# A change to a kernel

A Trainium2 kernel in raw Bass. Each change is traced through the code before it is run; then its result is given, and at the end why.

## The inputs

From the reference program:

~~~python
D_MODEL = 1024
BATCH = 1
SEQ = 512
DEPTH = 1
PLE_DIM = 256
D_MIX = D_MODEL
W_GRP = D_MIX // 4
N_HEADS_GRP = 4
HEAD_DIM = W_GRP // N_HEADS_GRP
GMLP_CHUNK = 128
RGLRU_CONV = 4
RGLRU_C = 8.0
HGRN_CHUNK = 64
POOL_WINDOWS = (2, 4, 8, 16)
D_FF = 2816
FFN_CONV = 3
EPS = 1e-6
COLS_A = 2 * W_GRP
COLS_B = 2 * W_GRP
COLS_C = 4 * W_GRP
COLS_D = W_GRP
OFF_B = COLS_A
OFF_C = OFF_B + COLS_B
OFF_D = OFF_C + COLS_C
D_PROJ = OFF_D + COLS_D
DEPTH_2 = 2
HEAD_DIM_2 = 64
ATTN_Q_HEADS = 8
ATTN_KV_HEADS = 2
ATTN_GROUP = ATTN_Q_HEADS // ATTN_KV_HEADS
ATTN_WIDTH = ATTN_Q_HEADS * HEAD_DIM_2
ATTN_KV_WIDTH = ATTN_KV_HEADS * HEAD_DIM_2
WINDOW = 128
ATTN_BLOCK = 128
RWKV_HEADS = 8
RWKV_WIDTH = RWKV_HEADS * HEAD_DIM_2
DECAY_LORA = 64
ICLR_LORA = 64
GATE_LORA = 128
RWKV_SIZES = (RWKV_WIDTH, RWKV_WIDTH, RWKV_WIDTH, DECAY_LORA, ICLR_LORA, GATE_LORA)
RWKV_COLS = sum(RWKV_SIZES)
RWKV_LN_EPS = 64e-5
RET_HEADS = 8
RET_WIDTH = RET_HEADS * HEAD_DIM_2
RET_CHUNK = 128
def setup_inputs(seed=0):
    out = dict(first_inputs(seed))
    for name, value in second_inputs(seed + 1).items():
        if name != "x":
            out[name + "_2"] = value
    return out
def setup_inputs(seed=0):
    import zlib
    import numpy as np
    out = dict(_drawn_inputs(seed))
    spreads = {}
    factors = {'a_ln_g': 8.0,
     'a_ln_b': 7.787,
     'b_ba': 8.0,
     'b_bx': 8.0,
     'c_norm_g': 5.286,
     'norm2_g': 2.71,
     'norm3_g': 26.327,
     'attn_q_norm_g_2': 8.0,
     'attn_k_norm_g_2': 8.0,
     'attn_sinks_2': 147.906,
     'rwkv_w2_2': 8.0,
     'rwkv_a0_2': 3.614,
     'rwkv_k_k_2': 7.183,
     'rwkv_k_a_2': 5.912,
     'rwkv_lnx_g_2': 6.065,
     'rwkv_lnx_b_2': 5.984,
     'norm2_g_2': 2.706}
    for name, (base, spread) in spreads.items():
        noise = np.random.default_rng([zlib.crc32(name.encode()), seed]).standard_normal(out[name].shape)
        drawn = base * np.exp(spread * noise) if base else spread * noise
        out[name] = jnp.asarray(drawn.astype(out[name].dtype))
    for name, factor in factors.items():
        out[name] = (out[name] * factor).astype(out[name].dtype)
    return out
~~~

## The kernel

This version passes the check below. Parts that the changes do not touch are left out, as marked.

~~~python
from contextlib import ExitStack
import numpy as np
import concourse.bass as bass
from concourse import mybir
F32, F32R, U32 = mybir.dt.float32, mybir.dt.float32r, mybir.dt.uint32
ACT, ALU = mybir.ActivationFunctionType, mybir.AluOpType
AX = mybir.AxisListType
P = 128
T = 512
NT = T // P
D = 1024
DC = D // P
LAYERS = 2
HD = 64
CH = 64
FFC = 2816 // P
# ... lines 17 to 20 left out
B1_IN, X_OUT, O_PAIRS, PE_PAIRS = 9, 4, 24, 8
# ... lines 22 to 28 left out
U_CW, U_CB, U_BA, U_BX, U_LAM, U_CN, U_DS, U_FW, U_FB = 0, 8, 10, 12, 14, 16, 18, 20, 20 + 3 * 2 * FFC
U_N = U_FB + 2 * FFC
def shape_constants():
# ... lines 32 to 41 left out
    inv = (1.0 / (np.float32(10000.0) ** (np.arange(half, dtype=np.float32) * np.float32(2.0) / np.float32(HD)))).astype(np.float32)
# ... lines 43 to 58 left out
    lev = [(i[:, None] // (2 * m) == i[None, :] // (2 * m)) & (i[:, None] % (2 * m) < m) & (i[None, :] % (2 * m) >= m)
           for m in (1, 2, 4, 8, 16, 32, 64)]
# ... lines 61 to 63 left out
    c["reset128"] = np.tile((t % P != 0) * 1.0, (P, 1))
# ... lines 65 to 80 left out
def build(nc, dram, out):
    ctx = ExitStack()
    with ctx:
# ... lines 84 to 99 left out
        K = {}
# ... lines 101 to 106 left out
        y_hi, _ = place("y_hi", (DC, T), F32R)
        y_lo, _ = place("y_lo", (DC, T), F32R)
        m1 = {}
# ... lines 110 to 116 stand in the diff
        sml, _ = place("sml", (64,))
        assert at[0] <= 229376, at[0]
# ... lines 119 to 182 left out
        bank = [ctx.enter_context(nc.psum_tensor(f"bank{s}", [P, T], F32)) for s in range(6)]
# ... lines 184 to 190 left out
        acc_free = [sem(f"acc_free{s}") for s in range(2)]
# ... lines 192 to 194 left out
        y_ready, x_in, squared = sem("y_ready"), [sem(f"x_in{c}") for c in range(DC)], sem("squared")
        h_pre, h_act = sem("h_pre"), sem("h_act")
        x_ready, hi_ready = sem("x_ready"), sem("hi_ready")
# ... lines 198 to 204 stand in the diff
            "z", "lora_in", "wa", "sig", "kks", "L", "exp", "nrm_in", "nrm", "rn", "root", "kh", "ops", "tr", "tok",
            "sc", "scev", "g1", "tl", "y", "yi", "g", "xt", "gev", "w", "wev", "au", "auev", "tq", "tev", "qev", "dd", "y0", "st",
            "yo", "gd", "ysq", "yvar", "yroot", "gate", "done")}
        s3 = {n: sem("rt_" + n) for n in (
            "z", "sw", "vT", "rot", "sc", "st", "ktr", "kz", "vt", "o", "rev", "osb", "osum", "root", "silu", "done")}
# ... lines 210 to 215 left out
        def mid(ap, n):
            return ap.unsqueeze(1).to_broadcast([ap.shape[0], n, ap.shape[1]])
        def r3(ap, k):
            return ap.rearrange("p (a b) -> p a b", a=k)
# ... lines 220 to 277 left out
        def _(pool):
            for s in range(2):
                pool.sem_inc(w_split[s], 1)
            def high_part(s, I, n):
# ... lines 282 to 284 left out
                nc.gpsimd.tensor_scalar(w_hi[:, s, 0:n], raw[:, s, 0:n], 1.0, 0.0, ALU.mult, ALU.add).then_inc(w_half[s], 1)
            def low_part(s, I, n):
# ... lines 287 to 289 left out
                nc.gpsimd.tensor_tensor(w_lo[:, s, 0:n], raw[:, s, 0:n], bits(w_hi[:, s, 0:n]),
                                        ALU.subtract).then_inc(w_split[s], 1)
            def split_pair(widths, I):
                for s in range(2):
                    high_part(s, I, widths[s] * P)
                    low_part(s, I, widths[s] * P)
# ... lines 296 to 303 left out
            split(B1_IN, (DC, DC), 0)
            tt = nc.gpsimd.tensor_tensor
            pool.wait_ge(s1["free"], 1)
            for j in range(2):
                lj = m1["td"][:, j, 0:T].rearrange("p (n t) -> p n t", n=NT)
# ... lines 309 to 315 stand in the diff
            pool.sem_inc(s1["kh"], 1)
# ... lines 317 to 323 stand in the diff
            for b in (A, B):
                nc.gpsimd.memset(b[:, :, 0:16], 0.0)
            def kept(dst, src):
                nc.gpsimd.tensor_scalar(dst, src, 1.0, 0.0, ALU.mult, ALU.add)
            def double(dst, src, w, rows, j):
                tt(dst[rows, j, 16:16 + T], src[rows, j, 16:16 + T], src[rows, j, 16 - w:16 - w + T], ALU.add)
            top, low, both = slice(0, HD), slice(HD, P), slice(0, P)
            kept(A[:, :, 16:], z[:, 12:14, :])
            pool.drain()
# ... lines 333 to 339 stand in the diff
            double(A, B, 2, low, 0)
            pool.drain()
# ... lines 342 to 347 stand in the diff
            double(A, B, 8, low, 1)
            pool.drain()
            tt(A[:, :, 16:], A[:, :, 16:], K["invcnt"][:], ALU.mult)
            pool.drain()
            tt(z[:, 12:14, :], A[:, :, 16:], z[:, 12:14, :], ALU.subtract)
# ... lines 353 to 358 left out
            with pool.Fori(0, LAYERS) as l:
# ... lines 360 to 362 left out
                for j in range(4):
# ... lines 364 to 380 left out
                    pool.wait_ge(s2["st"], l * 28 + 7 * j + 1)
# ... lines 382 to 392 left out
        def _(pe):
# ... lines 394 to 398 left out
            def slot(s, I, a, chunks, early=False):
                hi, lo = a
                if early:
                    pe.wait_ge(w_half[s], I + 1)
                else:
                    pe.wait_ge(w_split[s], I + 2)
                pe.wait_ge(acc_free[s], I + 1)
                pe.sem_inc(pe_turn, 1)
                n = len(chunks)
                for m, v in ((0, hi), (0, lo), (1, hi)):
                    w = (w_hi, w_lo)[m]
                    if early and m == 1:
                        pe.wait_ge(w_split[s], I + 2)
                        pe.sem_inc(pe_turn, 1)
                    for k, c in enumerate(chunks):
                        last = mm(acc[s][:], w[:, s, k * P:(k + 1) * P], v[:, c, :], v is hi and m == 0 and k == 0, m == 1 and k == n - 1)
                    if v is lo:
                        last.then_inc(hi_done[s], 1)
                last.then_inc(slot_done[s], 1)
            def late(s, I, a, chunks, ready, count, order=None):
                pe.wait_ge(w_split[s], I + 2)
                pe.wait_ge(acc_free[s], I + 1)
# ... lines 421 to 441 left out
            def hid_slots(I, n, count, ahead=0):
# ... lines 443 to 445 left out
                else:
                    pe.wait_ge(w_split[0], I + 2)
                    pe.wait_ge(acc_free[0], I + 1)
# ... lines 449 to 452 left out
                    pe.wait_ge(acc_free[1], I + 1)
# ... lines 454 to 464 left out
            def slots(pairs, I0, a, chunks):
                with pe.Fori(0, pairs) as i:
                    for s in range(2):
                        slot(s, I0 + i, a, chunks)
            xg, hid, yy, em = (xg_hi, xg_lo), (hid_hi, hid_lo), (y_hi, y_lo), (emb_hi, emb_lo)
            y1, y2, four = (y1_hi, y1_lo), (y2_hi, y2_lo), range(4)
            full = range(DC)
# ... lines 472 to 490 left out
            def pair(i):
                for s in range(2):
                    slot(s, i, xg, full)
            def transposed(b, src):
# ... lines 495 to 498 left out
                last.then_inc(s1["vT"], 1)
            pair(1)
            pair(2)
            pe.wait_ge(first_in, load_wait * len(FIRST))
            pe.wait_ge(s1["conv"], 1)
            for k, name in enumerate(("wa", "wx")):
                for j in range(2):
# ... lines 506 to 514 stand in the diff
            vtok = z[:, 14:16, :].rearrange("p a b -> p (a b)").rearrange("p (n c) -> p n c", n=NT)
            for j in range(2):
                for n in range(NT):
                    for p in range(2):
                        h = 2 * j + p
                        last = mm(bank[j][p * HD:(p + 1) * HD, n * P:(n + 1) * P], vtok[:, n, h * HD:(h + 1) * HD],
# ... lines 521 to 527 stand in the diff
                pe.wait_ge(s1["qk"], lev + 1)
                for half in range(2):
# ... lines 530 to 533 left out
                    elif count == 0:
                        pe.wait_ge(s1["gel"], 1)
# ... lines 536 to 544 left out
                    count += 1
                if lev == 0:
# ... lines 547 to 553 stand in the diff
                    for n in range(NT - 1):
                        for j in range(2):
# ... lines 556 to 566 stand in the diff
                        for j in range(2):
# ... lines 568 to 573 stand in the diff
                for n in range(1, NT):
                    sl = slice(n * P, (n + 1) * P)
                    mm(bank[4 + j][:, sl], states(n - 1)[:, j * P:(j + 1) * P], z[:, 14 + j, sl], n == 1, False, True)
# ... lines 577 to 584 left out
                last.then_inc(s1["os"], 1)
            pe.wait_ge(s1["pool"], 1)
# ... lines 587 to 595 stand in the diff
            slots(X_OUT - 1, B1_IN + X_OUT + 1, yy, rest)
            I = feed_forward(B1_IN + 2 * X_OUT, 0, DC, 2, 10)
            late(0, I, xg, full, xg_ready, 2 * DC)
            stats(3)
            slot(1, I, em, range(2))
# ... lines 601 to 604 left out
            with pe.Fori(0, LAYERS) as l:
# ... lines 606 to 609 left out
                def part(s, I, lo, hi):
                    for k in range(lo, hi):
                        if k == 0:
                            pe.wait_ge(w_half[s], I + 1)
                            pe.sem_inc(pe_turn, 1)
                            pe.wait_ge(acc_free[s], I + 1)
# ... lines 616 to 835 left out
                def values(n):
# ... lines 837 to 841 left out
                    last.then_inc(s3["vT"], 1)
# ... lines 843 to 940 left out
        def _(dve):
            v = nc.vector
            for s in range(2):
                dve.sem_inc(acc_free[s], 1)
            def tt(o, a, b, op=ALU.mult):
                return v.tensor_tensor(o, a, b, op)
            def done(s, I):
                dve.wait_ge(slot_done[s], I + 2)
            def splitted(hi, lo, src):
                v.tensor_copy(hi, src)
                dve.drain()
                return tt(lo, src, bits(hi), ALU.subtract)
# ... lines 953 to 959 left out
            def add_to_x(I0, rounds=None, final=False):
                def low_half(j):
                    dve.wait_ge(hi_ready, rounds + j + 1)
                    tt(sumsq[:], sumsq[:], bank[2 + j % 2][:], ALU.add)
                    tt(xg_lo[:, j, :], bank[j % 2][:], bits(xg_hi[:, j, :]), ALU.subtract).then_inc(xg_ready, 1)
                if rounds is not None:
                    v.memset(sumsq[:], 0.0)
                for j in range(DC):
                    done(j % 2, I0 + j // 2)
                    tt(x[:, j, :], x[:, j, :], acc[j % 2][:], ALU.add).then_inc(acc_free[j % 2], 1)
# ... lines 970 to 979 left out
            def scaled(s, I, dst):
                done(s, I)
                return tt(dst, acc[s][:], rstd[:])
            def hidden(j, gate, val, h=None):
# ... lines 984 to 986 left out
                splitted(hid_hi[:, j, :], hid_lo[:, j, :], h).then_inc(hid_ready, 1)
            def swiglu(I, pre0, rounds):
                for k, n in enumerate(PARTS):
                    with dve.Fori(0, n) as i:
                        scaled(0, I + i, ffn["t"][:]).then_inc(acc_free[0], 1)
                        dve.drain()
                        dve.sem_inc(h_pre, 1)
                        scaled(1, I + i, ffn["sq"][:]).then_inc(acc_free[1], 1)
# ... lines 995 to 1008 left out
            for c in range(DC):
                dve.wait_ge(hi_ready, c + 1)
                v.scalar_tensor_tensor(xg_lo[:, c, :], x[:, c, :], K["gains"][:, G_N1, c:c + 1], bits(xg_hi[:, c, :]),
                                       ALU.mult, ALU.subtract).then_inc(xg_ready, 1)
                tt(sumsq[:], sumsq[:], bank[c % 4][:], ALU.add)
                dve.drain()
                dve.sem_inc(squared, 1)
            norm_end(1)
# ... lines 1017 to 1028 stand in the diff
            def col(k):
                return vec[:, k:k + 1]
            for j in range(2):
                v.tensor_copy(m1["td"][:, j, 16:], z[:, 2 + j, :])
            dve.drain()
            for j in range(2):
                v.tensor_scalar(m1["ta"][:, j, :], m1["td"][:, j, 16:16 + T], col(U_CW + 4 * j + 3), col(U_CB + j), ALU.mult, ALU.add)
            dve.drain()
            for k in range(3):
                for j in range(2):
# ... lines 1039 to 1044 stand in the diff
            v.tensor_scalar(lp[1], lam, -1.0, None, ALU.mult)
            dve.drain()
# ... lines 1047 to 1053 stand in the diff
            dve.drain()
            v.reciprocal(lp[3], lp[3])
            dve.drain()
# ... lines 1057 to 1061 left out
            for k in range(17, 0, -2):
                tt(lp[5], lp[5], lp[4])
                dve.drain()
                v.tensor_scalar(lp[5], lp[5], 1.0 / k, None, ALU.add)
                dve.drain()
            tt(lp[5], lp[5], lp[3])
            dve.drain()
# ... lines 1069 to 1147 stand in the diff
                        o, a, b = (t.rearrange("p j (b s m) -> p (j b) s m", s=2, m=m)[:, :, second, :] for t in (o, a, b))
                    tt(o, a, b)
# ... lines 1150 to 1157 left out
            def added(tiles):
                if 0 in tiles:
                    dve.wait_ge(s1["kv"], 1)
                    ms(z[:, 8:10, :])
                    dve.drain()
                for n in tiles:
                    for j in range(2):
                        for p in range(2):
                            r, c = slice(p * HD, (p + 1) * HD), slice(j * P + p * HD, j * P + (p + 1) * HD)
                            new = bank[4 + n // 2][r, (n % 2) * 2 * P + c.start:(n % 2) * 2 * P + c.stop]
                            if n == 0:
                                v.tensor_copy(states(n)[r, c], new)
                            else:
                                v.scalar_tensor_tensor(states(n)[r, c], states(n - 1)[r, c], sml[r, 56 + 4 * j + n:57 + 4 * j + n], new,
                                                       ALU.mult, ALU.add)
                    dve.drain()
                    dve.sem_inc(s1["st"], 1)
            def partial(i):
                for s in range(2):
# ... lines 1177 to 1209 stand in the diff
                dve.wait_ge(s1["os"], j + 1)
                v.tensor_copy(m1["tb"][:, j, :], bank[4 + j][:])
                dve.drain()
                tt(m1["ta"][:, j, :], m1["tb"][:, j, :], m1["tb"][:, j, :])
# ... lines 1214 to 1216 left out
            for j in range(2):
                v.tensor_scalar(m1["tg"][:, j, :], bank[2 + j][:], col(U_DS + j), None, ALU.mult)
# ... lines 1219 to 1224 stand in the diff
            for j in range(2):
                v.scalar_tensor_tensor(m1["tb"][:, j, :], m1["tb"][:, j, :], col(U_CN + j), z[:, 10 + j, :], ALU.mult, ALU.mult)
            dve.drain()
            for j in range(2):
                splitted(y_hi[:, 4 + j, :], y_lo[:, 4 + j, :], m1["tb"][:, j, :]).then_inc(y_ready, 1)
# ... lines 1230 to 1236 left out
            for k, n in enumerate(PARTS):
# ... lines 1238 to 1241 left out
                with dve.Fori(0, n) as i:
                    c = i + sum(PARTS[:k])
                    for s in range(2):
# ... lines 1245 to 1247 left out
                        scaled(s, I + i, pad[:, 2:]).then_inc(acc_free[s], 1)
# ... lines 1249 to 1266 left out
            def embedding_gate(j):
                scaled(0, I + j, ffn["t"][:]).then_inc(acc_free[0], 1)
                dve.drain()
                dve.sem_inc(h_pre, 1)
            def embedding(j):
                dve.wait_ge(h_act, FFC + j + 1)
                done(1, I + j)
                tt(bank[1][:], acc[1][:], ffn["act"][:]).then_inc(acc_free[1], 1)
# ... lines 1275 to 1282 left out
            def low_half(c, count):
                dve.wait_ge(hi_ready, 3 * DC + count)
                v.scalar_tensor_tensor(xg_lo[:, c, :], x[:, c, :], K["gains"][:, G_L, c:c + 1], bits(xg_hi[:, c, :]),
                                       ALU.mult, ALU.subtract).then_inc(xg_ready, 1)
# ... lines 1287 to 1308 left out
            with dve.Fori(0, LAYERS) as l:
# ... lines 1310 to 1316 left out
                def shifted(i, s, j):
                    h, zj = bank[2 + s], z_rw[:, j, :]
                    scaled(s, I + i, h[:]).then_inc(acc_free[s], 1)
# ... lines 1320 to 1333 left out
                def decays(j, step):
                    zr, zk = z_rw[:, j, :], z_rw[:, 4 + j, :]
                    if step == 1:
                        after("sig", j, 1, 1)
                        dve.sem_inc(dve_turn, 1)
                        v.tensor_tensor_scan(Lr, K["reset64"][:], eM, 0.0, ALU.mult, ALU.add)
                        dve.drain()
                    elif step == 2:
                        tt(eM, Lr, eM, ALU.subtract)
                        v.tensor_scalar(rw["end"][:], in_chunks(Lr)[:, :, CH - 1], -DECAY, None, ALU.mult)
                        say("L")
                    elif step == 4:
                        after("sig", j, 1, 1)
                        dve.sem_inc(dve_turn, 1)
                        v.tensor_scalar(kp, ra, -1.0, pcol(V_KA + j, 1), ALU.add, ALU.mult)
                        dve.drain()
                    elif step == 5:
                        v.scalar_tensor_tensor(kp, kp, 1.0, zk, ALU.add, ALU.mult)
                        dve.drain()
                    elif step == 6:
                        v.scalar_tensor_tensor(bon, zr, pcol(V_RK + j, 1), kp, ALU.mult, ALU.mult)
                        say("nrm_in")
# ... lines 1356 to 1390 left out
                def rwkv_pair(j):
                    F = I + 2 * j
                    def take(s, k):
                        scaled(s, F + k, z_rt[:, 4 * j + 2 * k + s, :]).then_inc(acc_free[s], 1)
# ... lines 1395 to 1502 left out
                for i in range(AT_PAIRS):
                    for s in range(2):
                        scaled(s, I + i, z_at[:, 2 * i + s, :]).then_inc(acc_free[s], 1)
# ... lines 1506 to 1518 left out
                def gate(i, first):
                    scaled(0, first + i, ffn["t"][:]).then_inc(acc_free[0], 1)
                    dve.drain()
                    dve.sem_inc(o_gate, 1)
                def branch(i, first, dst):
                    dve.wait_ge(o_sig, l * O_PAIRS + i + 1)
                    done(1, first + i)
                    tt(dst, acc[1][:], ffn["act"][:]).then_inc(acc_free[1], 1)
# ... lines 1527 to 1640 left out
                with dve.Fori(0, DC) as j:
# ... lines 1642 to 1645 left out
                    splitted(hid_hi[:, j, :], hid_lo[:, j, :], ffn["h"][:]).then_inc(hid_ready, 1)
# ... lines 1647 to 1655 left out
        def _(act):
            def fn(o, i, f, **kw):
                return nc.scalar.activation(o, i, f, **kw)
# ... lines 1659 to 1665 left out
            LOG_EXP, EXP_TANH, SIGMOID, SILU, GELU, SQRT = (
                "natural_log_exp_and_others", "exp_and_others", "sigmoid_and_others", "silu_and_others",
                "gelu_apprx_tanh_and_others", "sqrt_and_others")
            def table(name):
                nc.scalar.preload_act_table_set(name)
# ... lines 1671 to 1676 left out
            def high_halves(added, gain):
                table(LOG_EXP)
                for j in range(DC):
                    act.wait_ge(x_ready, added + j + 1)
# ... lines 1681 to 1702 left out
            vec = K["vec1"]
            lp = [sml[:, 8 + 2 * k:10 + 2 * k] for k in range(8)]
            act.wait_ge(s1["la"], 1)
            fn(lp[2], lp[1], ACT.Exp).then_inc(s1["ea"], 1)
            table(GELU)
            act.wait_ge(s1["z"], 2)
            fn(z[:, 4:6, :], z[:, 4:6, :], ACT.Gelu_apprx_tanh).then_inc(s1["act1"], 1)
            table(SIGMOID)
            act.wait_ge(s1["ri"], 1)
# ... lines 1712 to 1776 stand in the diff
                m = 1 << lev
                for half in range(2):
                    act.wait_ge(s1["sc"], 2 * lev + half + 1)
                    for p in range(2):
# ... lines 1781 to 1789 stand in the diff
                fn(m1["ta"][:, j, :], bank[j][:], ACT.Ln, scale=1.0 / HD, bias=K["eps"][:, 0:1])
            act.drain()
            fn(m1["ta"][:], m1["ta"][:], ACT.Exp, scale=-0.5).then_inc(s1["o"], 1)
# ... lines 1793 to 1798 left out
            def finished(j):
# ... lines 1800 to 1802 left out
                fn(x[:, j, :], x[:, j, :], ACT.Identity, scale=K["gains"][:, G_FIN, j:j + 1]).then_inc(hi_ready, 1)
            def high_half(c):
                fn(xg_hi[:, c, :], x[:, c, :], ACT.Identity, scale=K["gains"][:, G_L, c:c + 1]).then_inc(hi_ready, 1)
            for j in range(PE_PAIRS):
                act.wait_ge(h_pre, FFC + j + 1)
                fn(ffn["act"][:], ffn["t"][:], ACT.Sigmoid).then_inc(h_act, 1)
# ... lines 1809 to 1820 left out
            with act.Fori(0, LAYERS) as l:
# ... lines 1822 to 1826 left out
                fn(z_rw[:, 13, :], z_rw[:, 13, :], ACT.Sigmoid).then_inc(s2["lora_in"], 1)
# ... lines 1828 to 1833 left out
                def sigmoids(j):
                    after("wa", j, 1, 1)
                    fn(rw["eM"][:], bank[0][:], ACT.Sigmoid, bias=vcol(V_W0 + j))
                    fn(rw["a"][:], bank[5][:], ACT.Sigmoid, bias=vcol(V_A0 + j)).then_inc(s2["sig"], 1)
                def keys(j):
                    fn(rw["kk"][:], z_rw[:, 4 + j, :], ACT.Identity, scale=vcol(V_KK + j))
                    fn(rw["sq"][:], z_rw[:, 4 + j, :], ACT.Square, scale=vcol(V_KK + j)).then_inc(s2["kks"], 1)
# ... lines 1841 to 1867 left out
                def rwkv_pair(j):
                    if j > 0:
                        read_out(j - 1)
                    fn(rw["AR"][:, :, 1, :], r3(rw["Lr"][:], NT), ACT.Exp, scale=-DECAY).then_inc(s2["exp"], 1)
# ... lines 1872 to 1877 left out
                    fn(rw["tokK"][:].rearrange("p n e -> p (n e)"), bank[5][:], ACT.Copy).then_inc(s2["tok"], 1)
# ... lines 1879 to 1906 left out
                    fn(rw["AU"][:, 0].rearrange("p n s t -> p (n s t)"), bank[0][:], ACT.Copy).then_inc(s2["auev"], 1)
# ... lines 1908 to 1926 left out
                def gate_sigmoid(i):
                    act.wait_ge(o_gate, l * O_PAIRS + i + 1)
                    act.sem_inc(act_turn, 1)
                    fn(ffn["act"][:], ffn["t"][:], ACT.Sigmoid).then_inc(o_sig, 1)
# ... lines 1931 to 1942 left out
                fn(z_at[:, 5, :], bank[5][:], ACT.Copy).then_inc(s4["root"], 1)
# ... lines 1944 to 1949 left out
                for n in range(NT):
                    after(s3, "vT", n)
                    fn(rt["vt"][:], bank[5][:], ACT.Copy).then_inc(s3["vt"], 1)
                    if n > 0:
                        after(s3, "done", n - 1)
                    fn(rt["gs"][:], tile_of(z_rt, 8, 4, n), ACT.Silu).then_inc(s3["silu"], 1)
# ... lines 1956 to 1959 left out
                    rsqrt(rt["sq"][:], r3(bank[4][:], 4), HD, 0).then_inc(s3["root"], 1)
# ... lines 1961 to 2004 left out
def slots(w, order=None):
    k, n = w.shape[0] // P, w.shape[1] // P
    s = w.reshape(k, P, n, P).transpose(2, 1, 0, 3)
    if order is not None:
        s = s[np.asarray(order)]
    return np.ascontiguousarray(s).reshape(-1, 2, P, k * P)
# ... lines 2011 to 2020 left out
def lay_out(a):
# ... lines 2022 to 2025 left out
    g = [f["norm1_g"], f["norm2_g"], f["norm3_g"], a["final_g"]]
    for l in range(LAYERS):
# ... lines 2028 to 2034 stand in the diff
    def ffn(name, up, down):
        pairs, at = slots(up, both), 0
# ... lines 2037 to 2043 left out
    conv = f["ffn_conv_w"].reshape(3, 2, FFC, P).transpose(3, 2, 1, 0).reshape(P, -1)
# ... lines 2045 to 2056 left out
    for l in range(LAYERS):
        w = {k[:-2]: v[l] for k, v in a.items() if k.endswith("_2")}
        s = slots(w["w_in"]).reshape(-1, P, DC * P)
        def take(order):
            return s[np.asarray(order)].reshape(-1, 2, P, DC * P)
# ... lines 2062 to 2097 left out
~~~

## The check

Each version is built for the chip and then run in the instruction-level simulator with its race detector on. The run must end, and the outputs must be finite and agree with the reference within bounds. A version can fail by a data race, a semaphore race, a deadlock, NaN or inf, wrong values, a read of memory that it has not written, or a refusal by the build. The simulator fills memory that was never written with NaN and refuses most reads of bytes that still belong to an earlier tile.

## Change 1, to the kernel above

~~~diff
--- before.py
+++ after.py
@@ -110,7 +110,7 @@
         for name, shape in (("ta", (2, T)), ("tb", (2, T)), ("tc", (2, T)), ("td", (2, T + 16)), ("te", (2, T)), ("tf", (2, T)),
                             ("tg", (2, T)), ("th", (2, T))):
             m1[name], _ = place("m1_" + name, shape)
-        KH_LEV, KV_LEV = 2, 4
+        KH_LEV, KV_LEV = 4, 5
         def states(n):
             return z[:, 8 + n // 2, (n % 2) * 2 * P:(n % 2 + 1) * 2 * P]
         att, _ = place("att", (2, 2, 4, P))
@@ -198,7 +198,7 @@
         x_final, stored = sem("x_final"), sem("stored")
         pool_turn, act_turn, pe_turn, dve_turn = sem("pool_turn"), sem("act_turn"), sem("pe_turn"), sem("dve_turn")
         s1 = {n: sem("b1_" + n) for n in (
-            "z", "vT", "iev", "act1", "vn", "wm", "sv", "conv", "ri", "sig", "la", "ea", "mlt", "scan", "hx", "hl", "lf", "lv",
+            "z", "vT", "iev", "act1", "vn", "wm", "sv", "conv", "ri", "sig", "la", "ea", "mlt", "scan", "hx", "rh", "hl", "qs", "lv",
             "ex", "qk", "sc", "scev", "sca", "free", "ed", "edx", "kh", "qe", "khT", "khv", "o", "kv", "st", "on", "os", "osq", "pool", "dwy", "sqr",
             "gel", "sil")}
         s2 = {n: sem("rw_" + n) for n in (
@@ -309,7 +309,6 @@
                 tt(z[:, 8 + j, :].rearrange("p (n t) -> p n t", n=NT), lj[:, :, P - 1:P].to_broadcast([P, NT, P]), lj, ALU.subtract)
             pool.drain()
             pool.sem_inc(s1["ed"], 1)
-            split_pair((4, 4), B1_IN)
             pool.wait_ge(s1["edx"], 1)
             tt(z[:, 8:10, :], z[:, 8:10, :], m1["te"][:], ALU.mult)
             pool.drain()
@@ -317,7 +316,7 @@
             tt(z[:, 14:16, :], z[:, 14:16, :], z[:, 6:8, :], ALU.mult)
             pool.drain()
             pool.sem_inc(s1["qe"], 1)
-            split_pair((4, 4), B1_IN + 1)
+            split_pair((4, 4), B1_IN)
             A, B = (z[:, s:s + 3, :].rearrange("p (s t) c -> p s (t c)", s=1)[:, 0, 0:2 * (T + 16)].rearrange("p (j c) -> p j c", j=2)
                     for s in (3, 0))
             pool.wait_ge(s1["z"], 9)
@@ -333,7 +332,7 @@
             double(B, A, 1, both, 0)
             pool.drain()
             double(B, A, 1, both, 1)
-            split_pair((4, 4), B1_IN + 2)
+            split_pair((4, 4), B1_IN + 1)
             pool.drain()
             kept(A[top, 0, 16:], B[top, 0, 16:])
             pool.drain()
@@ -342,6 +341,7 @@
             double(A, B, 2, both, 1)
             pool.drain()
             double(B, A, 4, both, 1)
+            split_pair((4, 4), B1_IN + 2)
             pool.drain()
             kept(A[top, 1, 16:], B[top, 1, 16:])
             pool.drain()
@@ -506,9 +506,10 @@
                     last = mm(bank[2 + 2 * k + j][:], K[name][:, j, :], m1["ta"][:, j, :], True, True)
             last.then_inc(s1["ri"], 1)
             pair(3)
-            pe.wait_ge(s1["z"], 3)
+            slot(0, 4, xg, full)
+            pe.wait_ge(s1["z"], 4)
             transposed(0, m1["tg"])
-            pair(4)
+            slot(1, 4, xg, full)
             pair(5)
             pe.wait_ge(s1["vn"], 1)
             pe.wait_ge(s1["wm"], 1)
@@ -521,7 +522,6 @@
                                   K["ws"][:, h, :], True, True)
             last.then_inc(s1["sv"], 1)
             pair(6)
-            pair(7)
             itok = z[:, 16:18, :].rearrange("p (s t) c -> p s (t c)", s=1)[:, 0, :].rearrange("p (n c) -> p n c", n=NT)
             count = 0
             for lev in range(8):
@@ -547,7 +547,8 @@
                     pe.wait_ge(s1["z"], 7)
                     pe.wait_ge(s1["sig"], 1)
                     transposed(4, m1["th"])
-                    pair(8)
+                if lev < 4:
+                    slot(lev % 2, 7 + lev // 2, xg, full)
                 if lev == KH_LEV:
                     pe.wait_ge(s1["kh"], 1)
                     pe.wait_ge(s1["iev"], 1)
@@ -556,11 +557,6 @@
                             o = bank[4 + n // 2][:, (2 * (n % 2) + j) * P:(2 * (n % 2) + j + 1) * P]
                             last = nc.tensor.transpose(o, z[:, 8 + j, n * P:(n + 1) * P], K["ident"][:])
                     last.then_inc(s1["khT"], 1)
-                if 2 <= lev < 6:
-                    if lev == 2:
-                        pe.wait_ge(y_ready, 4)
-                    for s in range(2):
-                        slot(s, B1_IN + lev - 2, yy, four)
                 if lev == KV_LEV:
                     pe.wait_ge(s1["khv"], 1)
                     for n in range(NT - 1):
@@ -568,6 +564,11 @@
                             last = mm(bank[4 + n // 2][:, (2 * (n % 2) + j) * P:(2 * (n % 2) + j + 1) * P], states(n)[:, j * P:(j + 1) * P],
                                       itok[:, n, j * P:(j + 1) * P], True, True)
                     last.then_inc(s1["kv"], 1)
+                if 4 <= lev < 7:
+                    if lev == 4:
+                        pe.wait_ge(y_ready, 4)
+                    for s in range(2):
+                        slot(s, B1_IN + lev - 4, yy, four)
             pe.wait_ge(s1["st"], NT - 1)
             pe.wait_ge(s1["qe"], 1)
             for j in range(2):
@@ -587,9 +588,11 @@
             for j in range(2):
                 last = mm(bank[2 + j][:], K["dw"][:, j, :], z[:, 12 + j, :], True, True)
             last.then_inc(s1["dwy"], 1)
+            slot(0, B1_IN + 3, yy, four)
             for j in range(2):
                 pe.wait_ge(s1["osq"], j + 1)
                 head_sums(bank[j][:], m1["ta"][:, j, :]).then_inc(s1["on"], 1)
+            slot(1, B1_IN + 3, yy, four)
             rest = range(4, DC)
             late(0, B1_IN + X_OUT, yy, rest, y_ready, 4, (2, 3, 0, 1))
             slot(1, B1_IN + X_OUT, yy, rest)
@@ -1017,12 +1020,13 @@
             ms(m1["td"][:])
             ms(att[:])
             dve.wait_ge(first_in, load_wait * len(FIRST))
-            def take(i, dst):
-                for s in range(2):
-                    scaled(s, i, dst[:, s, :]).then_inc(acc_free[s], 1)
-                dve.drain()
-                dve.sem_inc(s1["z"], 1)
-            take(0, z[:, 2:4, :])
+            def take(i, s, dst):
+                scaled(s, i, dst[:, s, :]).then_inc(acc_free[s], 1)
+                if s == 1:
+                    dve.drain()
+                    dve.sem_inc(s1["z"], 1)
+            for s in range(2):
+                take(0, s, z[:, 2:4, :])
             vtok = z[:, 14:16, :].rearrange("p (s t) c -> p s (t c)", s=1)[:, 0, :].rearrange("p (n c) -> p n c", n=NT)
             itok = z[:, 16:18, :].rearrange("p (s t) c -> p s (t c)", s=1)[:, 0, :].rearrange("p (n c) -> p n c", n=NT)
             vec = K["vec1"]
@@ -1039,6 +1043,8 @@
                     v.scalar_tensor_tensor(m1["ta"][:, j, :], m1["td"][:, j, 13 + k:13 + k + T], col(U_CW + 4 * j + k),
                                            m1["ta"][:, j, :], ALU.mult, ALU.add)
                 dve.drain()
+                if k == 0:
+                    take(1, 0, z[:, 4:6, :])
             dve.sem_inc(s1["conv"], 1)
             lam, lp = vec[:, U_LAM:U_LAM + 2], [sml[:, 8 + 2 * k:10 + 2 * k] for k in range(8)]
             v.tensor_scalar(lp[0], lam, -1.0, 0.0, ALU.mult, ALU.max)
@@ -1047,7 +1053,7 @@
             tt(lp[1], lp[1], lam, ALU.min)
             dve.drain()
             dve.sem_inc(s1["la"], 1)
-            take(1, z[:, 4:6, :])
+            take(1, 1, z[:, 4:6, :])
             tt(K["ws"][:], K["ws"][:], mid(K["causal"][:], 4)).then_inc(s1["wm"], 1)
             dve.wait_ge(s1["ea"], 1)
             v.tensor_scalar(lp[3], lp[2], 2.0, None, ALU.add)
@@ -1069,79 +1075,33 @@
             v.scalar_tensor_tensor(lp[0], lp[5], 2.0, lp[0], ALU.mult, ALU.add)
             dve.drain()
             v.tensor_scalar(lp[0], lp[0], 8.0, None, ALU.mult)
-            take(2, m1["tg"])
+            zf = z[:, 8:10, :]
+            for s in range(2):
+                take(2, s, zf)
             dve.wait_ge(s1["sig"], 1)
             for j in range(2):
                 v.tensor_scalar(z[:, 2 + j, :], z[:, 2 + j, :], lp[0][:, j:j + 1], None, ALU.mult)
-            tt(m1["ta"][:], m1["ta"][:], m1["te"][:])
+            tt(m1["ta"][:], m1["ta"][:], z[:, 16:18, :])
             dve.drain()
             dve.sem_inc(s1["mlt"], 1)
-            take(3, z[:, 0:2, :])
-            dve.wait_ge(s1["act1"], 2)
-            st = sml[:, 24:48].rearrange("p (n c) -> p n c", n=NT)
-            ag = sml[:, 48:56].rearrange("p (n c) -> p n c", n=NT)
-            for n in range(NT):
-                v.bn_stats(st[:, n, :], vtok[:, n, :])
-            dve.drain()
-            for n in range(NT):
-                v.bn_aggr(ag[:, n, :], st[:, n, :])
-            dve.drain()
-            dve.sem_inc(s1["lv"], 1)
-            take(4, z[:, 8:10, :])
-            dve.wait_ge(s1["scan"], 1)
-            tt(m1["tb"][:], m1["tb"][:], m1["td"][:, :, 0:T])
-            dve.drain()
-            dve.sem_inc(s1["hx"], 1)
-            dve.wait_ge(s1["sqr"], 1)
-            for n in range(NT):
-                v.tensor_scalar(vtok[:, n, :], vtok[:, n, :], ag[:, n, 0:1], sml[:, n:n + 1], ALU.subtract, ALU.mult)
-            dve.drain()
-            tt(vtok, vtok, mid(K["lng"][:], NT))
-            dve.drain()
-            tt(vtok, vtok, mid(K["lnb"][:], NT), ALU.add)
-            dve.drain()
-            dve.sem_inc(s1["vn"], 1)
-            zf = z[:, 8:10, :]
-            v.scalar_tensor_tensor(m1["tf"][:], zf, -1.0, zf, ALU.mult, ALU.min)
-            dve.drain()
-            dve.sem_inc(s1["lf"], 1)
-            dve.wait_ge(s1["hl"], 1)
-            tt(m1["ta"][:], m1["ta"][:], m1["tb"][:])
-            dve.drain()
-            for j in range(2):
-                v.tensor_tensor_scan(m1["tb"][:, j, :], m1["tc"][:, j, :], m1["ta"][:, j, :], 0.0, ALU.mult, ALU.add)
-            dve.drain()
-            tt(m1["tb"][:], m1["tb"][:], z[:, 4:6, :])
-            dve.drain()
-            splitted(y_hi[:, 2, :], y_lo[:, 2, :], m1["tb"][:, 0, :])
-            take(5, z[:, 6:8, :])
-            splitted(y_hi[:, 3, :], y_lo[:, 3, :], m1["tb"][:, 1, :])
+            take(3, 0, m1["tg"])
             dve.wait_ge(s1["sil"], 1)
-            v.scalar_tensor_tensor(m1["ta"][:], zf, 0.0, m1["tf"][:], ALU.min, ALU.subtract)
-            dve.drain()
+            v.scalar_tensor_tensor(m1["th"][:], zf, 0.0, m1["tf"][:], ALU.min, ALU.subtract)
+            take(3, 1, m1["tg"])
             lf = m1["td"][:, :, 0:T]
             for j in range(2):
-                v.tensor_tensor_scan(lf[:, j, :], K["reset128"][:], m1["ta"][:, j, :], 0.0, ALU.mult, ALU.add)
-            dve.wait_ge(s1["act1"], 3)
-            dve.wait_ge(s1["sv"], 1)
-            for j in range(2):
-                tt(r3(m1["tg"][:, j, :], NT), r3(bank[j][:], NT), mid(K["bs"][:, j, :], NT), ALU.add)
-            dve.drain()
-            dve.sem_inc(s1["gel"], 1)
-            for j in range(2):
-                tt(m1["tg"][:, j, :], m1["tg"][:, j, :], z[:, j, :])
-            dve.drain()
+                v.tensor_tensor_scan(lf[:, j, :], K["reset128"][:], m1["th"][:, j, :], 0.0, ALU.mult, ALU.add)
             dve.drain()
             dve.sem_inc(s1["free"], 1)
             def decays(lev):
-                m, e = 1 << lev, m1[("ta", "tf")[lev % 2]]
+                m, e = 1 << lev, m1[("tf", "ta")[lev % 2]]
                 for j in range(2):
                     lj = lf[:, j, :].rearrange("p (b m) -> p b m", m=2 * m)
                     tt(e[:, j, :].rearrange("p (b m) -> p b m", m=2 * m), lj, lj[:, :, m - 1:m].to_broadcast([P, T // (2 * m), 2 * m]), ALU.subtract)
                 dve.drain()
                 dve.sem_inc(s1["ex"], 1)
             def decayed(lev):
-                m, e, k = 1 << lev, m1[("ta", "tf")[lev % 2]], lev % 2
+                m, e, k = 1 << lev, m1[("tf", "ta")[lev % 2]], lev % 2
                 for second, dst, src in ((1, ("tb", "tg")[k], z[:, 6:8, :]), (0, ("tc", "th")[k], m1["te"][:])):
                     o, a, b = m1[dst][:], e[:], src
                     if lev >= 2:
@@ -1177,33 +1137,79 @@
                     done(s, B1_IN + i)
                     tt(x[:, 2 * i + s, :], x[:, 2 * i + s, :], acc[s][:], ALU.add).then_inc(acc_free[s], 1)
             decays(0)
-            take(6, m1["th"])
+            take(4, 0, z[:, 0:2, :])
+            dve.wait_ge(s1["scan"], 1)
+            tt(m1["tb"][:], m1["tb"][:], z[:, 16:18, :])
+            dve.drain()
+            dve.sem_inc(s1["hx"], 1)
+            dve.wait_ge(s1["act1"], 2)
+            st = sml[:, 24:48].rearrange("p (n c) -> p n c", n=NT)
+            ag = sml[:, 48:56].rearrange("p (n c) -> p n c", n=NT)
+            for n in range(NT):
+                v.bn_stats(st[:, n, :], vtok[:, n, :])
+            dve.drain()
+            for n in range(NT):
+                v.bn_aggr(ag[:, n, :], st[:, n, :])
+            dve.drain()
+            dve.sem_inc(s1["lv"], 1)
+            take(4, 1, z[:, 0:2, :])
+            dve.wait_ge(s1["sqr"], 1)
+            for n in range(NT):
+                v.tensor_scalar(vtok[:, n, :], vtok[:, n, :], ag[:, n, 0:1], sml[:, n:n + 1], ALU.subtract, ALU.mult)
+            dve.drain()
+            tt(vtok, vtok, mid(K["lng"][:], NT))
+            dve.drain()
+            tt(vtok, vtok, mid(K["lnb"][:], NT), ALU.add)
+            dve.drain()
+            dve.sem_inc(s1["vn"], 1)
+            take(5, 0, z[:, 6:8, :])
+            dve.wait_ge(s1["rh"], 1)
+            tt(m1["ta"][:], m1["ta"][:], m1["tb"][:])
+            dve.drain()
+            for j in range(2):
+                v.tensor_tensor_scan(m1["tb"][:, j, :], m1["tc"][:, j, :], m1["ta"][:, j, :], 0.0, ALU.mult, ALU.add)
+            dve.drain()
             decays(1)
+            take(5, 1, z[:, 6:8, :])
+            tt(m1["tb"][:], m1["tb"][:], z[:, 4:6, :])
+            dve.drain()
+            for j in range(2):
+                splitted(y_hi[:, 2 + j, :], y_lo[:, 2 + j, :], m1["tb"][:, j, :])
+            dve.wait_ge(s1["act1"], 3)
+            dve.wait_ge(s1["sv"], 1)
+            for j in range(2):
+                tt(r3(m1["tg"][:, j, :], NT), r3(bank[j][:], NT), mid(K["bs"][:, j, :], NT), ALU.add)
+            dve.drain()
+            dve.sem_inc(s1["gel"], 1)
+            tt(z[:, 0:2, :], m1["tg"][:], z[:, 0:2, :])
+            dve.drain()
+            take(6, 0, m1["th"])
+            dve.wait_ge(s1["qs"], 1)
             for lev in range(7):
-                dve.wait_ge(s1["hl"], lev + 2)
+                dve.wait_ge(s1["hl"], lev + 1)
                 if lev == 1:
                     dve.wait_ge(s1["vT"], 2)
                 decayed(lev)
-                dve.sem_inc(s1["qk"], 1)
-                if lev == 0:
-                    for j in range(2):
-                        splitted(y_hi[:, j, :], y_lo[:, j, :], m1["tg"][:, j, :])
-                    dve.drain()
-                    dve.sem_inc(y_ready, 4)
-                    take(7, z[:, 10:12, :])
-                if lev == 2:
-                    take(8, z[:, 12:14, :])
+                dve.sem_inc(s1["qk"], 2 if lev == 6 else 1)
                 if 0 < lev < 6:
                     chosen(lev - 1)
-                    decays(lev + 1)
-                if 2 < lev < 6:
-                    partial(lev - 3)
-                if lev == KV_LEV + 1:
-                    added(range(1))
-                if lev == KV_LEV + 2:
-                    added(range(1, NT - 1))
-            dve.sem_inc(s1["qk"], 1)
-            partial(3)
+                if lev == 0:
+                    take(6, 1, m1["th"])
+                if lev < 5:
+                    decays(lev + 2)
+                if lev in (1, 2):
+                    j = lev - 1
+                    splitted(y_hi[:, j, :], y_lo[:, j, :], z[:, j, :])
+                    dve.drain()
+                    dve.sem_inc(y_ready, 2)
+                    take(7, j, z[:, 10:12, :])
+                if lev in (3, 4):
+                    take(8, lev - 3, z[:, 12:14, :])
+                if lev == 5:
+                    partial(0)
+            added(range(NT - 1))
+            partial(1)
+            partial(2)
             dve.wait_ge(s1["sca"], 4)
             chosen(7)
             for j in range(2):
@@ -1219,6 +1225,7 @@
             dve.drain()
             for j in range(2):
                 splitted(y_hi[:, 6 + j, :], y_lo[:, 6 + j, :], m1["tg"][:, j, :]).then_inc(y_ready, 1)
+            partial(3)
             dve.wait_ge(s1["o"], 1)
             tt(m1["tb"][:], m1["tb"][:], m1["ta"][:])
             dve.drain()
@@ -1712,65 +1719,75 @@
             for j in range(2):
                 fn(z[:, 2 + j, :], bank[2 + j][:], ACT.Sigmoid, bias=vec[:, U_BA + j:U_BA + j + 1])
             for j in range(2):
-                last = fn(m1["te"][:, j, :], bank[4 + j][:], ACT.Sigmoid, bias=vec[:, U_BX + j:U_BX + j + 1])
+                last = fn(z[:, 16 + j, :], bank[4 + j][:], ACT.Sigmoid, bias=vec[:, U_BX + j:U_BX + j + 1])
             last.then_inc(s1["sig"], 1)
-            table(GELU)
-            act.wait_ge(s1["vT"], 1)
-            for b in range(2):
-                last = fn(z[:, 14 + b, :], bank[b][:], ACT.Gelu_apprx_tanh)
-            last.then_inc(s1["act1"], 1)
-            act.wait_ge(s1["z"], 4)
-            fn(z[:, 0:2, :], z[:, 0:2, :], ACT.Gelu_apprx_tanh).then_inc(s1["act1"], 1)
+            act.wait_ge(s1["z"], 3)
+            fn(m1["te"][:], z[:, 8:10, :], ACT.Sigmoid, scale=-1.0)
+            table(LOG_EXP)
+            fn(m1["tf"][:], z[:, 8:10, :], ACT.Abs)
+            act.drain()
+            fn(m1["tf"][:], m1["tf"][:], ACT.Exp, scale=-1.0)
+            act.drain()
+            fn(m1["tf"][:], m1["tf"][:], ACT.Ln, bias=1.0).then_inc(s1["sil"], 1)
             table(EXP_TANH)
             act.wait_ge(s1["mlt"], 1)
             fn(m1["tc"][:], z[:, 2:4, :], ACT.Exp, scale=-1.0)
             fn(m1["tb"][:], z[:, 2:4, :], ACT.Tanh)
             table(LOG_EXP)
             act.drain()
-            inv = m1["td"][:, :, 0:T]
+            inv = z[:, 16:18, :]
             fn(inv, m1["tb"][:], ACT.Ln, bias=1.0)
             act.drain()
             fn(inv, inv, ACT.Exp, scale=-1.0).then_inc(s1["scan"], 1)
+            def decay(lev):
+                act.wait_ge(s1["ex"], lev + 1)
+                e = m1[("tf", "ta")[lev % 2]]
+                fn(e[:], e[:], ACT.Abs)
+                act.drain()
+                fn(e[:], e[:], ACT.Exp, scale=-1.0).then_inc(s1["hl"], 1)
+            decay(0)
+            table(GELU)
+            act.wait_ge(s1["vT"], 1)
+            for b in range(2):
+                last = fn(z[:, 14 + b, :], bank[b][:], ACT.Gelu_apprx_tanh)
+            last.then_inc(s1["act1"], 1)
+            table(LOG_EXP)
             act.wait_ge(s1["lv"], 1)
             ag = sml[:, 48:56].rearrange("p (n c) -> p n c", n=NT)
             rsqrt(sml[:, 0:4], ag[:, :, 1], 1, 0).then_inc(s1["sqr"], 1)
             table(SQRT)
             act.wait_ge(s1["hx"], 1)
-            fn(m1["tb"][:], m1["tb"][:], ACT.Sqrt, scale=2.0).then_inc(s1["hl"], 1)
-            table(SIGMOID)
-            act.wait_ge(s1["lf"], 1)
-            fn(m1["te"][:], z[:, 8:10, :], ACT.Sigmoid, scale=-1.0)
-            table(LOG_EXP)
-            fn(m1["tf"][:], m1["tf"][:], ACT.Exp)
-            act.drain()
-            fn(m1["tf"][:], m1["tf"][:], ACT.Ln, bias=1.0).then_inc(s1["sil"], 1)
+            fn(m1["tb"][:], m1["tb"][:], ACT.Sqrt, scale=2.0).then_inc(s1["rh"], 1)
+            table(GELU)
+            act.wait_ge(s1["z"], 5)
+            fn(z[:, 0:2, :], z[:, 0:2, :], ACT.Gelu_apprx_tanh).then_inc(s1["act1"], 1)
             table(SILU)
             act.wait_ge(s1["z"], 6)
-            fn(z[:, 6:8, :], z[:, 6:8, :], ACT.Silu)
+            fn(z[:, 6:8, :], z[:, 6:8, :], ACT.Silu).then_inc(s1["qs"], 1)
             table(LOG_EXP)
-            for lev in range(7):
-                act.wait_ge(s1["ex"], lev + 1)
-                e = m1[("ta", "tf")[lev % 2]]
-                fn(e[:], e[:], ACT.Abs)
-                act.drain()
-                fn(e[:], e[:], ACT.Exp, scale=-1.0).then_inc(s1["hl"], 1)
-                if lev == 0:
-                    act.wait_ge(s1["vT"], 2)
-                    for b in range(2):
-                        last = fn(z[:, 16 + b, :], bank[4 + b][:], ACT.Copy)
-                    last.then_inc(s1["iev"], 1)
-                if lev == 1:
-                    act.wait_ge(s1["ed"], 1)
-                    fn(z[:, 8:10, :], z[:, 8:10, :], ACT.Exp)
-                    fn(z[:, 14:16, :], m1["td"][:, :, 0:T], ACT.Exp)
-                    for j in range(2):
-                        last = fn(sml[:, 56 + 4 * j:60 + 4 * j], r3(m1["td"][:, j, 0:T], NT)[:, :, P - 1], ACT.Exp)
-                    last.then_inc(s1["edx"], 1)
-                if lev == KH_LEV + 1:
-                    act.wait_ge(s1["khT"], 1)
-                    for n in range(NT - 1):
-                        last = fn(states(n), bank[4 + n // 2][:, (n % 2) * 2 * P:(n % 2 + 1) * 2 * P], ACT.Copy)
-                    last.then_inc(s1["khv"], 1)
+            decay(1)
+            decay(2)
+            act.wait_ge(s1["vT"], 2)
+            for b in range(2):
+                last = fn(z[:, 16 + b, :], bank[4 + b][:], ACT.Copy)
+            last.then_inc(s1["iev"], 1)
+            decay(3)
+            decay(4)
+            act.wait_ge(s1["ed"], 1)
+            fn(z[:, 8:10, :], z[:, 8:10, :], ACT.Exp)
+            fn(z[:, 14:16, :], m1["td"][:, :, 0:T], ACT.Exp)
+            for j in range(2):
+                last = fn(sml[:, 56 + 4 * j:60 + 4 * j], r3(m1["td"][:, j, 0:T], NT)[:, :, P - 1], ACT.Exp)
+            last.then_inc(s1["edx"], 1)
+            decay(5)
+            decay(6)
+            act.wait_ge(s1["khT"], 1)
+            for n in range(NT - 1):
+                last = fn(states(n), bank[4 + n // 2][:, (n % 2) * 2 * P:(n % 2 + 1) * 2 * P], ACT.Copy)
+            last.then_inc(s1["khv"], 1)
+            table(SILU)
+            act.wait_ge(s1["z"], 8)
+            fn(z[:, 10:12, :], z[:, 10:12, :], ACT.Silu)
             for lev in (5, 6):
                 if lev == 5:
                     act.wait_ge(s1["scev"], 10)
@@ -1781,9 +1798,6 @@
                         for r in range(0, P, 2 * m):
                             last = fn(att[r:r + m, half, p, :, r + m:r + 2 * m], r3(bank[2 * half + p][r:r + m, :], 4)[:, :, r + m:r + 2 * m], ACT.Copy)
                     last.then_inc(s1["sca"], 1)
-            table(SILU)
-            act.wait_ge(s1["z"], 8)
-            fn(z[:, 10:12, :], z[:, 10:12, :], ACT.Silu)
             table(LOG_EXP)
             for j in range(2):
                 act.wait_ge(s1["on"], j + 1)
@@ -2028,7 +2042,7 @@
         g += [a["norm1_g_2"][l], a["norm2_g_2"][l]]
     g.append(a["norm1_g_2"][0])
     d["gains"] = np.ascontiguousarray(np.stack([columns(v) for v in g], 1))
-    d["w1_in"] = slots(f["w_in"], [4, 5, 6, 7, 2, 3, 0, 1, 10, 11, 8, 9, 12, 13, 14, 15, 16, 17])
+    d["w1_in"] = slots(f["w_in"], [4, 5, 6, 7, 10, 11, 2, 3, 0, 1, 8, 9, 12, 13, 14, 15, 16, 17])
     for k in range(2):
         d[f"w1_out{k}"] = slots(f["w_out"][k * 4 * P:(k + 1) * 4 * P])
     both = [c for j in range(FFC) for c in (j, FFC + j)]
~~~

### Trace

1. Hunks in order.
 - KH_LEV/KV_LEV go from 2, 4 to 4, 5.
 - Semaphore "lf" is dropped; "rh" and "qs" are added.
 - Pool: the splits of output pairs B1_IN to +2 move later.
 - PE: pairs 4, 7 and 8 are cut into single slots; output slots move to levels 4 to 6, and the last to after `dwy`.
 - DVE: `take(i, s, dst)` works per half; gates, forget path, levels and partials are reordered; the input sigmoid moves from te to z[16:18]; decay buffers swap to ("tf","ta").
 - ACT: reordered, with `decay(lev)`; `inv` moves from td to z[16:18].
 - Host: w1_in order is now 4,5,6,7,10,11,2,3,0,1,8,9 and so on.

2. Do weights meet destinations? Column pair (10,11) was index 4 into z[8:10]; it is now index 2, `take(2, s, zf)`. (2,3) is index 3 into tg; (0,1) is index 4 into z[0:2]; (8,9) stays index 5 into z[6:8]. All agree.

3. Count of "z". Only s == 1 increments, after a drain: takes 0 to 8 give 1 to 9. ACT waits 2 (z[4:6]), 3 (zf), 5 (z[0:2]), 6 (z[6:8]), 8 (z[10:12]); PE waits 4 (tg) and 7 (th); Pool waits 9. Each names the right take. `take(7, j, ...)` passes s=j, so z[10] comes at level 1 and z[11] at level 2.

4. Early cycle through the accumulators? PE slot(0,2) needs acc_free[0] >= 3, which `take(1, 0, ...)` gives inside the conv loop; that take needs only slot(0,1). slot(1,2) needs take(1,1), which follows "conv" and "la" with no wait on PE's later work. slot(0,4) needs take(3,0), which precedes the "sil" wait. "sil" needs only z >= 3 and "sig". transposed(0, tg) needs take(3,1), after "sil". No cycle.

5. Forget path. ACT writes te and tf from zf while SIGMOID, then LOG_EXP, is loaded, drains between dependent ops, and raises "sil" on Ln. DVE writes th, and the drain in take(3,1) stands before the scan reads th. lf in td: is any td reader left? The conv reads are on DVE and drained, and `inv` no longer lives there. "free" then lets Pool overwrite z[8:10]; its ACT and DVE readers ended before it.

6. z[16:18] has three lives. ACT's sigmoid is read by DVE's product before "mlt"; ACT writes inv after waiting "mlt"; DVE reads inv before "hx", and ACT waits "hx" before the Copy that fills itok. Every handover has a semaphore.

7. ta, tb and tc in the recurrence. decays(0) writes tf, already consumed. ta is multiplied and scanned, drained, and only then does decays(1) write ta. tb is split into y 2 and 3, and decayed(0) rewrites tb after several drains. "rh" follows "hx" on ACT, and neither side waits on a later step of the other: ACT's decay(0) needs ex 1, vT 1 needs take(3,1), and "lv" needs act1 2.

8. ACT against DVE over levels. ex is 1 and 2 before the loop; level 0 gives 3, up to level 4 giving 7. ACT's decay(2) waits 3, which level 0 gives after hl >= 1. vT 2 needs z 7, which take(6,1) gives at level 0. decay(3) and decay(4) wait 4 and 5, from levels 1 and 2. decays(lev+2) has the parity of lev and overwrites the tile decayed(lev) has just read, on the same queue. The wait at level lev is hl >= lev+1, and decay alone increments hl now, so the removed sqrt increment matches the lowered counts.

9. tg and th reuse: decayed(1) writes both. transposed(4, th) is guarded by `dve.wait_ge(s1["vT"], 2)` at lev 1. tg was folded into z[0:2] and drained, and PE's read of it ended before act1 2. tb/tc of level 0 are rewritten at level 2, after chosen(0) at level 1. The body of chosen is left out, as is its score wait. At level 6 chosen(4) has already run at level 5.

10. "ed" and Pool. Does Pool get there while ACT stands at the ed wait after decay(4)? Pool first splits nine input pairs. If the second half of pair 8 needs slot(1,7), that is issued at PE level 1, which needs qk 2 and take(6,1). Both are available with hl 1 and 2. Then ed, edx, kh, qe follow. DVE level 5 waits hl 6, which comes after edx; PE level 4 waits kh with qk 5 already possible. No circle.

11. Output slots. Slot pair 9 at PE level 4 needs y_ready 4 (levels 1 and 2 add 2 each), take(8,0) at level 3, take(8,1) at level 4, and Pool's split after "qe", which needs pair 8 done at PE levels 2 and 3. Pair 10 at level 5 needs partial(0), done at DVE level 5 once pair 9 is done. PE meets "khv" before pair 10: ACT gives it after decay(6) (ex 7 from level 4) and khT. Pair 11 needs partial(1), after added(range(3)), whose "kv" came at PE level 5. Pool's split of pair 11 precedes its "pool" increment and needs only pair 10. Pair 12 needs partial(2), before DVE's sca wait; the Pool split for it is among lines left out, and PE now uses it after waiting "pool", which is later than before.

12. Does "qk" by 2 at level 6 release level 7 too early? Its operands are in lines left out; the level writes after it are only `added` on z[8:10] and partials on x, and the removed gap held nothing else. The threshold 8 is still only reached after decayed(6).

13. Banks 4 and 5: transposed(4) is read by ACT before "iev", and PE waits iev before the kh transposes; ACT copies before "khv", PE then writes kv, and DVE reads after "kv". The Trainium skill states that two engines on one bank and quadrant collide, so each such edge is needed, and each is printed. The memset of z[8:10] in `added` follows "kv", which marks PE's last read of those states. z[14:16]: the Exp overwrites vtok after ex 3, which follows DVE's "sv" wait.

14. Pool's A and B cover z[3:6] and z[0:3]. z[0] and z[1] are split into y at levels 1 and 2, z 9 comes at level 4, and z[2:6] was consumed before. Covered.

15. Tail: partial(3) waits pair 12; slot(1,12) follows "on", which needs only "osq", raised earlier on DVE. The late slot's acc_free 14 comes from partial(3), before the "o" wait. ACT reloads LOG_EXP before the Ln, and the SILU table moved ahead only spans Copies.

16. Forecast. The riskiest access is decayed(1) overwriting th while PE transposes it, closed by the vT 2 wait; next is the ed/hl chain, which closes without a circle. Nothing printed fails, so a pass is expected, with some doubt left for the lines omitted.

Verdict before the run: it passes the check (chance of passing: 77 in 100).

### Result

The version passed the check. It also gave the right result on a Trainium2 chip.

## Why change 1 passed

A near version failed with a data race:

~~~text
RaceCondition: Single-core race (core 0)
WRITE(m1_ta_79) without proper synchronization with prior op READ(m1_ta_79) which is DVE instruction #95, but this WRITE is only synchronized with DVE instructions through #94.
Prior Instruction I-8875 : DVE TensorScalarPtr out=[dt.float32@m1_tb_80_set:[[1024, 128], [1, 512]]] in=[dt.float32@m1_tc_81_set:[[1024, 128], [1, 512]], 0, dt.float32@m1_ta_79_set:[[1024, 128], [1, 512]]] op0=AluOpType.mult reverse0=False op1=AluOpType.add reverse1=False apply_transpose=False is_tensor_scalar_addr=False is_scalar_tensor_tensor=True is_tensor_tensor_scan=True negate_second_output=False 
[cut]
~~~

From that version to this one:

~~~diff
--- before.py
+++ after.py
@@ -1169,4 +1169,5 @@
             for j in range(2):
                 v.tensor_tensor_scan(m1["tb"][:, j, :], m1["tc"][:, j, :], m1["ta"][:, j, :], 0.0, ALU.mult, ALU.add)
+            dve.drain()
             decays(1)
             take(5, 1, z[:, 6:8, :])
~~~

The place most easily broken is the second life of `m1["ta"]`. After the swap in `e = m1[("tf", "ta")[lev % 2]]`, `decays(1)` writes ta, the tile that the recurrence has just read in `v.tensor_tensor_scan(m1["tb"][:, j, :], m1["tc"][:, j, :], m1["ta"][:, j, :], 0.0, ...)`. No semaphore stands between them. One `dve.drain()` after the scan loop makes both scans finish before the subtract in `decays(1)` writes ta.

The near version lacks exactly that line, and nothing else differs. Its message names a prior DVE instruction that is a tensor_tensor_scan, writes m1_tb and reads m1_tc and m1_ta: this scan. The writer is cut off; it is likely the first-stage subtract of `decays(1)`, the next printed write to ta. "only synchronized with DVE instructions through #94" shows the rule, which comes from the message: order on the DVE queue alone does not count as synchronization for a write after a read. The drain at the end of `decays` comes after its own writes, so it could not help.

Whether the chip would suffer without the line is not run. The skill page on VectorE reports stale same-engine read-after-write, and does not measure this write-after-read.

The trace in hindsight. The forecast was right. Step 7 decided it: "ta is multiplied and scanned, drained, and only then does decays(1) write ta" names the very drain that the near version lacks. Step 16 ranked th above ta as the riskiest access, although the near run broke at ta.

Step 8 closes the overwrite by `decays(lev+2)` with "on the same queue", a reason that the message shows to be insufficient. At level 0 the drain inside `take(6, 1, m1["th"])` closes it; from level 1 on the drain would lie in lines left out. Steps 9, 11 and 12 also rested on omitted lines (the body of `chosen`, the split of the last output pair, the operands of level 7). The pass settles these doubts for the simulator; the chip run gave the right result once.

To carry over. When a reordering gives a scratch tile a new writer on the Vector queue right after an instruction that reads it, look for a drain or wait between the read and the write; the checker does not accept queue order alone.
